# A change to a kernel

A Trainium2 kernel in raw Bass. Each change is traced through the code before it is run; then its result is given, and at the end why.

## The inputs

From the reference program:

~~~python
D_MODEL = 2048
BATCH = 1
SEQ = 256
DEPTH = 2
CHUNK = 64
N_MIXERS = 2
N_A = (DEPTH + 1) // 2
N_B = DEPTH // 2
RMS_EPS = 1e-6
A_HEAD = 64
A_HEADS = D_MODEL // A_HEAD
A_DECAY_LORA = max(32, int(round(1.8 * D_MODEL ** 0.5 / 32)) * 32)
A_AAA_LORA = max(32, int(round(1.8 * D_MODEL ** 0.5 / 32)) * 32)
A_MV_LORA = max(32, int(round(1.3 * D_MODEL ** 0.5 / 32)) * 32)
A_GATE_LORA = max(32, int(round(0.6 * D_MODEL ** 0.8 / 32)) * 32)
A_GN_EPS = A_HEAD * 1e-5
B_HEADS = 16
B_HEAD_DIM = 128
B_KV_RANK = 512
B_IDX_HEADS = 8
B_IDX_DIM = 128
TOPK_MAX = 256
Q_BLOCK = 128
B_Q_W = B_HEADS * B_HEAD_DIM
B_QI_W = B_IDX_HEADS * B_IDX_DIM
B_IN_W = B_Q_W + B_KV_RANK + B_QI_W + B_IDX_DIM + B_IDX_HEADS
B_SCALE = B_HEAD_DIM ** -0.5
B_IDX_W_SCALE = (B_IDX_HEADS ** -0.5) * (B_IDX_DIM ** -0.5)
D_FF = ((8 * D_MODEL // 3 + 255) // 256) * 256
kernel_name = 'hybrid_rwkv7_dsa_adaln_encoder'
~~~

The reference program's inputs, by name, type and shape:

~~~text
x: float32 [1, 256, 2048]
c: float32 [1, 2048]
ada_w: float32 [2, 2048, 12288]
ada_b: float32 [2, 12288]
a_mu: float32 [1, 6, 2048]
a_w_rkv: float32 [1, 3, 2048, 2048]
a_w0: float32 [1, 2048]
a_w1: float32 [1, 2048, 96]
a_w2: float32 [1, 96, 2048]
a_a0: float32 [1, 2048]
a_a1: float32 [1, 2048, 96]
a_a2: float32 [1, 96, 2048]
a_v0: float32 [0, 2048]
a_v1: float32 [0, 2048, 64]
a_v2: float32 [0, 64, 2048]
a_g1: float32 [1, 2048, 256]
a_g2: float32 [1, 256, 2048]
a_k_k: float32 [1, 2048]
a_k_a: float32 [1, 2048]
a_r_k: float32 [1, 32, 64]
a_ln_w: float32 [1, 2048]
a_ln_b: float32 [1, 2048]
a_w_o: float32 [1, 2048, 2048]
b_w_in: float32 [1, 2048, 3720]
b_kv_norm: float32 [1, 512]
b_kidx_norm: float32 [1, 128]
b_w_uk: float32 [1, 16, 128, 512]
b_w_uv: float32 [1, 16, 512, 128]
b_w_o: float32 [1, 2048, 2048]
f_w1: float32 [2, 2048, 5632]
f_w3: float32 [2, 2048, 5632]
f_w2: float32 [2, 5632, 2048]
final_norm: float32 [2048]
~~~

## The kernel

This version passes the check below. Parts that the changes do not touch are left out, as marked.

~~~python
from contextlib import ExitStack
import concourse.bass as bass
from concourse import mybir
P = 128
T = 256
D = 2048
KT = D // P
FF = 5632
FT = FF // P
HD = 64
C = 64
NC = T // C
# ... lines 13 to 38 left out
PROLOGUE_ONLY = ("c_loaded", "rows_loaded", "x_loaded", "set", "ident", "blk", "mask_step", "masks", "sig_c", "silu_c", "x_even",
# ... lines 40 to 264 left out
class Program:
# ... lines 266 to 285 left out
    def s(self, name):
        if name not in self.sems:
            self.sems[name] = self.nc.alloc_semaphore(name)
        return self.sems[name]
    def arm(self, eng, names):
        for name in names:
            eng.sem_inc(self.s(name), 1)
    def layout(self):
# ... lines 294 to 319 left out
        self.ident, self.ones, self.blk = square("ident"), square("ones"), square("blk")
# ... lines 321 to 356 left out
        self.R = []
# ... lines 358 to 364 left out
        for j in range(2):
            b = {}
            for n in ("rho_al", "rho_al_now"):
# ... lines 368 to 370 left out
            for n in ("Xd", "Dd", "A1", "A2", "D2", "X2", "W", "E", "F", "B", "Vt", "Kt", "Bt"):
# ... lines 372 to 375 left out
            for n in ("Rr", "Uu", "S"):
# ... lines 377 to 397 left out
        self.ps = self.ctx.enter_context(nc.psum_tensor("ps", [P, 8, 512], F32))
# ... lines 399 to 430 left out
        last = None
# ... lines 432 to 476 left out
    def prologue(self, first):
        nc, s, ps, I = self.nc, self.s, self.ps, self.i
# ... lines 479 to 494 left out
        with nc.Block() as block:
# ... lines 496 to 508 left out
            def _(pool):
                self.arm(pool, LINEAR_ARMED)
                for t, v in ((self.ident, 0.0), (self.ones, 1.0), (self.blk, 0.0)):
# ... lines 512 to 515 left out
                nc.gpsimd.affine_select(out=self.ident[:], in_=self.ident[:], compare_op=ALU.not_equal, fill=1.0, base=0,
                                        pattern=[[-1, P]], channel_multiplier=1).then_inc(s("ident"), 1)
                pool.wait_ge(s("ident"), 1)
# ... lines 519 to 608 left out
            def _(pe):
                pe.wait_ge(s("ident"), 1)
                pe.wait_ge(s("rows_loaded"), 16 * len(rows))
                for n, (t, r, at) in enumerate(tables):
                    last = nc.tensor.transpose(ps[:, 4 + n // 4, (n % 4) * P:(n % 4) * P + r], self.prow[0:r, t, :],
                                               self.ident[0:r, 0:r])
                last.then_inc(s("rows_turned"), 1)
                pe.wait_ge(s("x_loaded"), 16)
                for n in range(8):
                    if n >= 4:
                        pe.wait_ge(s("x_even") if n % 2 == 0 else s("x_odd"), n // 2 - 1)
                    for mm in range(2):
                        for a in range(2):
                            last = nc.tensor.transpose(ps[:, n % 4, (2 * mm + a) * P:(2 * mm + a + 1) * P],
                                                       self.xin[:, a, (2 * n + mm) * P:(2 * n + mm + 1) * P], self.ident[:])
# ... lines 624 to 804 left out
    def loras(self, following):
        nc, s, ps, I = self.nc, self.s, self.ps, self.i
# ... lines 807 to 817 left out
        with nc.Block() as block:
# ... lines 819 to 858 left out
            def _(pe):
                for n, (units, kt, cols, banks, done) in ((0, ((0, 1), 8, 96, (4,), "lora_w")), (2, ((2, 3, 4, 5), 4, 256, (6, 7), "lora_g")),
                                                         (1, ((6, 7), 8, 96, (5,), "lora_a"))):
                    for u in units:
# ... lines 863 to 867 left out
                        for b, bank in enumerate(banks):
                            width = min(cols, P)
                            for kk in range(kt):
                                last = nc.tensor.matmul(ps[0:width, bank, 0:T], w[:, kk, b * P:b * P + width], self.lmix[n][:, k0 + kk, :],
# ... lines 872 to 899 left out
    def rwkv(self):
        nc, s, ps, R = self.nc, self.s, self.ps, self.R
        H = (slice(0, HD), slice(HD, P))
# ... lines 903 to 934 left out
        with nc.Block() as block:
# ... lines 936 to 975 left out
            def _(act):
                def copy(name, dst, src, scale=1.0):
                    nc.scalar.activation(dst, src, ACT.Copy, scale=scale).then_inc(s(name), 1)
                def prep_v(i):
                    for j in range(2):
                        b = R[j]
                        act.wait_ge(s(f"in_loaded{j}"), i * 16 + 16)
                        act.wait_ge(s("bd_zeroed"), 8)
                        past(act, i, "tok_V")
                        for h in range(2):
                            last = nc.scalar.activation(b["vb"][H[h], :, H[h]], chunks(b["in"][H[h], 2, :]), ACT.Copy)
# ... lines 987 to 1005 left out
                def stage_M(i, post):
                    for j in range(2) if post else ():
                        at(act, i - 1, "Yp", j)
                        at(act, i, "ka", j)
                        nc.scalar.activation(chunks(R[j]["q1"][H[0], :]), bank4(j, 0)[H[0], :, H[0]], ACT.Copy).then_inc(s("y0"), 1)
                    for j in range(2):
                        at(act, i, "M1", j)
                        copy("Pi_end", R[j]["Pi_end"][:, 0:NC], chunks(R[j]["Pi"][:])[:, :, C - 1])
                        copy("rho_al_now", R[j]["rho_al_now"][:].rearrange("p c q n -> p (c q n)"),
                             R[j]["rho_al"][:].rearrange("p c q n -> p (c q n)"))
                    for j in range(2):
                        at(act, i, "tokp_V", j)
                        copy("tok_V", R[j]["Vt"][:], bank4(j, 1))
                    for j in range(2) if post else ():
                        ycsq(i - 1, j)
                    for j in range(2):
                        at(act, i, "tokp_K", j)
                        copy("tok_K", R[j]["Kt"][:], bank4(j, 2))
# ... lines 1024 to 1035 left out
                def stage_N(i, prep):
                    for name, bank, dst in (("D2", 0, "D2"), ("X2", 1, "X2"), ("tok_B", 3, "Bt"), ("D4", 2, "Dd"), ("X4", 3, "Xd"),
                                            ("D8", 1, "D2"), ("T16", 3, "X2"), ("T32", 3, "X2")):
                        for j in range(2):
                            at(act, i, "tokp_B" if name == "tok_B" else name + "p", j)
                            copy(name, R[j][dst][:], bank4(j, bank), -1.0 if name == "tok_B" else 1.0)
# ... lines 1042 to 1052 left out
                def stage_C(i):
                    for c in range(NC):
                        for j in range(2):
                            act.wait_ge(s("Rp"), i * 8 + (2 * c + j + 1))
                            copy("R", R[j]["Rr"][:], ps[:, 4 * j + 2, c * P:(c + 1) * P])
                        if c < NC - 1:
                            for j in range(2):
                                act.wait_ge(s("Sp"), i * 6 + (2 * c + j + 1))
                                nc.scalar.activation(R[j]["S"][:], ps[:, 4 * j + 1, c * P:(c + 1) * P], ACT.Copy,
                                                     scale=R[j]["Pi_end"][:, c:c + 1]).then_inc(s("S"), 1)
# ... lines 1063 to 1072 left out
                for j in range(2):
                    at(act, L - 1, "Yp", j)
                    nc.scalar.activation(chunks(R[j]["q1"][H[0], :]), bank4(j, 0)[H[0], :, H[0]], ACT.Copy).then_inc(s("y0"), 1)
# ... lines 1076 to 1079 left out
            def _(dve):
                def tt(name, out, a, b, op):
                    nc.vector.tensor_tensor(out, a, b, op).then_inc(s(name), 1)
                def col(i, first, j):
                    return self.pv[:, bass.ds(i * 2 + (first + j), 1)]
                def prep_a(i):
                    for j in range(2):
# ... lines 1087 to 1089 left out
                        nc.vector.tensor_scalar(b["q1"][:], b["in"][:, 1, :], col(i, PV_KK, j), None, MUL).then_inc(s("q1"), 1)
# ... lines 1091 to 1095 left out
                def prep_b(i, j):
# ... lines 1097 to 1102 left out
                    nc.vector.tensor_scalar(b["k2"][:], a, col(i, PV_KA, j), self.omka[:, bass.ds(i * 2 + j, 1)], MUL, ADD).then_inc(s("t1"), 1)
# ... lines 1104 to 1107 left out
                    nc.vector.scalar_tensor_tensor(b["bon"][:], r, col(i, PV_RK, j), b["k2"][:], MUL, MUL).then_inc(s("rb"), 1)
# ... lines 1109 to 1115 left out
                def prep_d(i, j):
# ... lines 1117 to 1121 left out
                    past(dve, i, "rho_al_now")
                    past(dve, i, "tokp_B")
                    at(dve, i, "Px", j)
                    for name, dst, x_, y_ in (("al", b["rho_al"][:, :, 0], b["kk"], b["Px"]), ("rho", b["rho_al"][:, :, 1], None, b["Pi"])):
# ... lines 1126 to 1131 left out
                def product(name, dst, x_, y_):
                    for h in range(2):
                        last = nc.vector.tensor_tensor(dst[H[h], :, H[h]], chunks(x_[H[h], :]), chunks(y_[H[h], :]), MUL)
                    last.then_inc(s(name), 1)
                def stage_M(i, post):
                    for j in range(2):
# ... lines 1138 to 1140 left out
                        if post:
                            nc.vector.tensor_copy(chunks(b["q1"][H[1], :]), bank4(j, 0)[H[1], :, H[1]]).then_inc(s("y1"), 1)
                        nc.vector.memset(b["S"][:], 0.0).then_inc(s("S0"), 1)
                    for j in range(2):
                        b = R[j]
                        at(dve, i, "M2", j)
                        tt("B", b["B"][:], wide(j, 2, 0), bc(self.m_B), MUL)
                        tt("F", b["F"][:], wide(j, 2, 1), bc(self.m_F), MUL)
                    for j in range(2):
                        b = R[j]
                        at(dve, i, "M1", j)
                        tt("Xd", b["Xd"][:], wide(j, 0, 0), bc(self.m_Xd), MUL)
                        tt("E", b["E"][:], wide(j, 0, 1), bc(self.m_E), MUL)
                    for j in range(2):
                        b = R[j]
                        if post:
                            centred(i - 1, j)
                        at(dve, i, "Xd", j)
                        tt("P1", b["W"][:], bc(self.ident), b["Xd"][:], SUB)
                    for j in range(2):
                        b = R[j]
                        at(dve, i, "M3", j)
                        tt("Dd", b["Dd"][:], bank4(j, 0), bc(self.m_D), MUL)
                        tt("A1", b["A1"][:], bank4(j, 0), bc(self.m_A1), MUL)
                        tt("A2", b["A2"][:], bank4(j, 0), bc(self.m_A2), MUL)
                def centred(i, j):
                    at(dve, i, "meanp", j)
                    nc.vector.scalar_tensor_tensor(R[j]["kk"][:], ps[:, 4 * j + 3, 0:T], -1.0 / HD, R[j]["q1"][:], MUL, ADD).then_inc(s("yc"), 1)
                def gated(i):
                    for j in range(2):
                        b = R[j]
                        at(dve, i, "rsv", j)
                        tt("yn", b["q1"][:], b["kk"][:], b["Px"][:], MUL)
                    for j in range(2):
                        b = R[j]
                        at(dve, i, "yn", j)
                        nc.vector.tensor_scalar(b["q1"][:], b["q1"][:], col(i, PV_LNW, j), col(i, PV_LNB, j), MUL, ADD).then_inc(s("yln"), 1)
                    for j in range(2):
                        b = R[j]
                        at(dve, i, "yln", j)
                        at(dve, i, "bon_now", j)
                        tt("yb", b["q1"][:], b["q1"][:], b["bon_now"][:], ADD)
                    for j in range(2):
                        b = R[j]
                        at(dve, i, "yb", j)
                        dve.wait_ge(s(f"g_loaded{j}"), i * 16 + 16)
                        tt("yg", b["k2"][:], b["q1"][:], b["g"][:], MUL)
                    for j in range(2):
                        at(dve, i, "yg", j)
                        nc.vector.tensor_copy(self.hid_hi[:, bass.ds(i * 2 + j, 1), :], R[j]["k2"][:].unsqueeze(1)).then_inc(s("y_hi"), 1)
                    for j in range(2):
                        at(dve, i, "y_hi", j)
                        m = bass.ds(i * 2 + j, 1)
                        tt("y_lo", self.hid_lo[:, m, :], R[j]["k2"][:].unsqueeze(1), self.hid_hi[:, m, :].bitcast(F32), SUB)
                def stage_N(i, prep):
                    if prep:
                        prep_a(i + 1)
                    ada_half(dve, i, 9)
                    for name, bank, op, prev in (("P2", 0, ADD, "P1"), ("P3", 0, ADD, "P2"), ("P4", 2, ADD, "P3"), ("Z1", 1, None, None),
                                                 ("W32", 0, SUB, "P4"), ("Z2", 1, None, None), ("W64", 0, SUB, "W32")):
                        for j in range(2):
                            b = R[j]
                            at(dve, i, name + "p", j)
                            if op is None:
                                nc.vector.tensor_copy(b["Xd"][:], bank4(j, bank)).then_inc(s(name), 1)
                            else:
                                at(dve, i, prev, j)
                                tt(name, b["W"][:], b["W"][:], bank4(j, bank), op)
                        if prep and name in ("P2", "P3"):
                            prep_b(i + 1, 0 if name == "P2" else 1)
                        if prep and name == "W32":
                            prep_c(i + 1)
                        for n in {"P3": (10,), "P4": (11, 12), "Z1": (13, 14), "W32": (15,)}.get(name, ()):
                            ada_half(dve, i, n)
                    dve.wait_ge(s("ada_summed"), i + (sums0 + 1))
                    nc.vector.tensor_tensor(self.mod[:, bass.ds(i * 8 + 32, 8)], ps[:, 1, 0:8],
                                            self.pv[:, bass.ds(i * 8 + (PV_ADA + 32), 8)], ADD).then_inc(s("mod_ready"), 1)
                def stage_C(i, prep):
                    for c in range(NC):
                        for j in range(2):
                            dve.wait_ge(s("Up"), i * 8 + (2 * c + j + 1))
                            nc.vector.tensor_copy(R[j]["Uu"][:], ps[:, 4 * j + 3, c * P:(c + 1) * P]).then_inc(s("U"), 1)
                        if prep and c < 2:
                            prep_d(i + 1, c)
                            prep_e(i + 1, c)
                        if prep:
                            for n in ((), (), (0, 1, 2), (3, 4))[c]:
                                ada_half(dve, i + 1, n)
# ... lines 1229 to 1235 stand in the diff
                prep_c(0)
                for j in range(2):
                    prep_d(0, j)
                    prep_e(0, j)
                stage_M(0, False)
                for n in range(9):
                    ada_half(dve, 0, n)
                with dve.Fori(0, L - 1) as i:
                    stage_N(i, True)
                    stage_C(i, True)
                    stage_M(i + 1, True)
                    for n in range(5, 8):
                        ada_half(dve, i + 1, n)
                    gated(i)
                    ada_half(dve, i + 1, 8)
                stage_N(L - 1, False)
                stage_C(L - 1, False)
                for j in range(2):
                    at(dve, L - 1, "Yp", j)
                    nc.vector.tensor_copy(chunks(R[j]["q1"][H[1], :]), bank4(j, 0)[H[1], :, H[1]]).then_inc(s("y1"), 1)
                for j in range(2):
                    centred(L - 1, j)
# ... lines 1258 to 1266 stand in the diff
                        last = nc.tensor.transpose(ps[:, 4 * j + bank, c * P:(c + 1) * P], src[:, c], self.ident[:])
                    last.then_inc(s(name), 1)
                def prep(i):
                    for j in range(2):
                        b = R[j]
                        at(pe, i, "sq", j)
                        nc.tensor.matmul(ps[:, 4 * j + 2, 0:T], self.blk[:], b["kk"][:], start=True, stop=True)
                        at(pe, i, "rb", j)
# ... lines 1275 to 1282 stand in the diff
                def var(i, j):
                    at(pe, i, "ycsq", j)
                    nc.tensor.matmul(ps[:, 4 * j + 3, T:2 * T], self.blk[:], R[j]["rk"][:], start=True, stop=True).then_inc(s("varp"), 1)
                def stage_M(i, post):
                    for j in range(2):
# ... lines 1288 to 1304 stand in the diff
                        turn4("tokp_V", j, 1, R[j]["vb"])
                    for j in range(2):
                        at(pe, i, "F", j)
                        turn4("tokp_K", j, 2, R[j]["ka"])
                    for j in range(2) if post else ():
                        var(i - 1, j)
                steps = (
                    ("D2p", 0, "Xd", "Dd", ("A2",)), ("X2p", 1, "Dd", "Xd", ("tok_V",)), ("tokp_B", 3, "be", None, ()),
                    ("D4p", 2, "X2", "D2", ("D2", "X2", "tok_K")), ("X4p", 3, "D2", "X2", ("tok_B",)),
                    ("P2p", 0, "D2", "W", ("P1",)),
                    ("D8p", 1, "Xd", "Dd", ("D4", "X4")), ("P3p", 0, "Dd", "W", ("P2",)),
                    ("P4p", 2, "D2", "W", ("D8", "P3")),
                    ("T16p", 3, "W", None, ("P4",)), ("Z1p", 1, "A1", "W", ()),
                    ("W32p", 0, "X2", "Xd", ("T16", "Z1")),
                    ("T32p", 3, "W", None, ("W32",)), ("Z2p", 1, "A2", "W", ()),
                    ("W64p", 0, "X2", "Xd", ("T32", "Z2")),
                )
                def stage_N(i, more):
                    for name, bank, lhsT, rhs, needs in steps:
                        for j in range(2):
                            if name == "tokp_B":
                                past(pe, i, "lnv")
                            for n in needs:
                                at(pe, i, n, j)
# ... lines 1329 to 1334 stand in the diff
                    pe.wait_ge(s("ada_added"), i * 8 + 40)
                    for m in range(8):
                        for h in range(2):
                            last = nc.tensor.matmul(ps[:, 1, m:m + 1], self.ada_acc[:, (8 * h + m) * P:(8 * h + m + 1) * P],
                                                    self.ones[:, 0:1], start=h == 0, stop=h == 1)
                    last.then_inc(s("ada_summed"), 1)
                def stage_C(i, more):
                    for c in range(NC):
                        col = slice(c * P, (c + 1) * P)
                        for j in range(2):
                            b = R[j]
                            if c == 0:
                                at(pe, i, "S0", j)
                                at(pe, i, "rho_al_now", j)
                                if more:
# ... lines 1350 to 1380 stand in the diff
                stage_M(0, False)
                with pe.Fori(0, L - 1) as i:
                    stage_N(i, True)
                    stage_C(i, True)
                    stage_M(i + 1, True)
                stage_N(L - 1, False)
                stage_C(L - 1, False)
                for j in range(2):
                    at(pe, L - 1, "y0", j)
                    at(pe, L - 1, "y1", j)
                    mean(L - 1, j)
                for j in range(2):
                    var(L - 1, j)
    def ffn(self, layer, pieces, following):
        I = self.i
        w1, w3 = (I[n][layer].rearrange("(k p) n -> p k n", p=P) for n in ("f_w1", "f_w3"))
        w2 = I["f_w2"][layer]
        runs = ((0, 16), (16, 16), (32, 12))
        phases = []
        for t0, nt in runs:
            def up(i, u, t0=t0):
                q = u % 4
                return (w1 if u < 4 else w3)[:, q * UK:(q + 1) * UK, bass.ds(i * COLS + t0 * P, COLS)], (UK, COLS)
            phases.append((dict(source=up, size=UNIT), nt // 2, UK))
            phases.append((dict(source=self.unit_sources(w2[t0 * P:(t0 + nt) * P], nt // 4), size=nt // 4 * COLS), 4, nt // 4))
        for n, (phase, pairs, kt) in enumerate(phases):
            after = phases[n + 1][0] if n + 1 < len(phases) else following
            if n % 2 == 0:
                prepare = None if n else Normed(self, 6 * layer + 3, 6 * layer + 4)
                self.linear("up", phase, pairs, after, self.act, prepare, Glu(self, pairs), pieces[n])
            else:
                self.linear("down", phase, pairs, after, self.hid, None, AddGated(self, 6 * layer + 5, n == 5),
                            pieces[n], kt)
    def ffn_first(self, layer):
        w1, w3 = (self.i[n][layer].rearrange("(k p) n -> p k n", p=P) for n in ("f_w1", "f_w3"))
        def up(i, u):
            q = u % 4
            return (w1 if u < 4 else w3)[:, q * UK:(q + 1) * UK, bass.ds(i * COLS, COLS)], (UK, COLS)
        return dict(source=up, size=UNIT)
    def index_key(self, following):
        nc, s, ps = self.nc, self.s, self.ps
        s0, p0 = self.split_units, self.pairs
        self.split_units += 8
        self.pairs += 1
        n = 2 * 136
        with nc.Block() as block:
            @block.sync
            def _(sp):
                for u in range(RAW):
                    sp.wait_ge(s("unit_split"), s0 + u + 1)
                    self.load_unit(sp, u, following["source"](0, u))
            @block.scalar
            def _(act):
                for u in range(RAW):
                    self.split_hi(act, 0, u, s0, p0, n)
                act.wait_ge(s("unit_used"), s0 + 8)
                nc.scalar.activation(self.small_beside_proj[:, 0], ps[:, 4:6, T:2 * T], ACT.Copy).then_inc(s("key_small"), 1)
            @block.vector
            def _(dve):
                for u in range(RAW):
                    self.split_lo(dve, 0, u, s0, n)
                dve.wait_ge(s("key_small"), 1)
                nc.vector.tensor_tensor(self.kiw[:], ps[:, 4:6, 0:T], self.small_beside_proj[:, 0], ADD).then_inc(s("kiw"), 1)
            @block.tensor
            def _(pe):
                for u in range(RAW):
                    pe.wait_ge(s("unit_split"), s0 + u + 1)
                    self.multiply(u, 2, 2 * u, KT, 136, ((0, P), (8, 136)), self.act, (4, 5)).then_inc(s("unit_used"), 1)
    def index(self):
        nc, s, ps = self.nc, self.s, self.ps
        width = (P, T)
        jobs = [(qt, h) for h in range(IH) for qt in range(2)]
        barr = (self.barr[:, 0:P], self.barr[:, P:P + T])
        with nc.Block() as block:
            @block.scalar
            def _(act):
                for c in range(5):
                    if c >= 2:
                        act.wait_ge(s("isq_used"), c - 1)
                    src = self.proj[:, 16 + c, :] if c < 4 else self.kiw[:, 0, :]
                    nc.scalar.activation(self.tmp[:, c % 2, :], src, ACT.Square).then_inc(s("isq"), 1)
                for n, (bank, scale, dst) in enumerate(((6, 1.0 / KVR, self.rstd[:]), (7, 1.0 / P, self.tmp[:, 0, :]))):
                    act.wait_ge(s("isq_used"), 5)
                    nc.scalar.activation(dst, ps[:, bank, 0:T], ACT.Ln, scale=scale, bias=self.cst[:, 0:1]).then_inc(s("iln"), 1)
# ... lines 1465 to 1514 left out
            def _(pe):
# ... lines 1516 to 1520 left out
                for qt in range(2):
                    last = nc.tensor.transpose(ps[:, 7, qt * P:(qt + 1) * P], self.kiw[:, 1, qt * P:(qt + 1) * P], self.ident[:])
                last.then_inc(s("wq_turned"), 1)
                for kt in range(2):
                    for c in range(4):
                        pe.wait_ge(s("ckvn"), c + 1)
                        last = nc.tensor.transpose(ps[:, kt, c * P:(c + 1) * P], self.ckvn[:, c, kt * P:(kt + 1) * P], self.ident[:])
# ... lines 1528 to 1534 left out
    def heads(self):
        nc, s, ps, A = self.nc, self.s, self.ps, self.A
        parts = (slice(0, P), slice(P, P + T))
        with nc.Block() as block:
# ... lines 1539 to 1608 left out
            def _(pe):
                with pe.Fori(0, HEADS // 2) as i:
                    def w(name, j):
                        pe.wait_ge(s(name), i * 2 + (j + 1 + one(name)))
                    for j in range(2):
                        pe.wait_ge(s(f"uk_loaded{j}"), i * 16 + 16)
                        pe.wait_ge(s("pT"), i * 2 + 1)
                        for c in range(4):
                            last = nc.tensor.transpose(ps[:, 4 * j, c * P:(c + 1) * P], A[j]["uk"][:, c * P:(c + 1) * P], self.ident[:])
# ... lines 1618 to 1639 left out
                    for j in range(2):
                        w("probs", j)
                        for n, col in enumerate((0, P, 2 * P)):
                            last = nc.tensor.transpose(ps[:, 4 * j, n * P:(n + 1) * P], A[j]["prf"][:, col:col + P], self.ident[:])
# ... lines 1644 to 1651 left out
    def final(self):
        nc, s, ps = self.nc, self.s, self.ps
        n0 = self.norms
        with nc.Block(no_gpsimd_drain=True) as block:
# ... lines 1656 to 1678 left out
            def _(pe):
                self.sum_squares(pe, n0)
                for k in range(KT):
# ... lines 1682 to 1684 left out
                    for a in range(2):
                        last = nc.tensor.transpose(ps[:, k % 4, a * P:(a + 1) * P], self.nt[:, k % 2, a * P:(a + 1) * P], self.ident[:])
# ... lines 1687 to 1776 left out
~~~

## The check

Each version is built for the chip and then run in the instruction-level simulator with its race detector on. The run must end, and the outputs must be finite and agree with the reference within bounds. A version can fail by a data race, a semaphore race, a deadlock, NaN or inf, wrong values, a read of memory that it has not written, or a refusal by the build. The simulator fills memory that was never written with NaN and refuses most reads of bytes that still belong to an earlier tile. The race detector takes semaphore waits and drains, with what follows from them, as order. Queue order serves between TensorE's matmuls and transposes, except in the row-tile case below; on another engine it does not order a compute instruction's write after an earlier compute instruction's read, whatever the distance. It also counts as data races, when nothing orders them, two engines on one PSUM bank and 32-partition quadrant, reads included; two matmuls from different row tiles of one tiling mode into one bank and quadrant; and two Pool instructions in which different Q7 cores both read or both write the same 16 partitions, the cores being counted from each operand's start partition. A wait on an engine's compute instruction covers its earlier compute instructions. Most reads of SBUF or PSUM bytes last written under another tensor's name are refused, padding included.

## Change 1, to the kernel above

~~~diff
--- before.py
+++ after.py
@@ -1229,7 +1229,8 @@
                 for j in range(2):
                     for n in ("rho_al", "be", "ka", "vb"):
                         nc.vector.memset(R[j][n][:], 0.0).then_inc(s("bd_zeroed"), 1)
-                dve.wait_ge(s("bd_zeroed"), 8)
+                nc.vector.memset(ps[:], 0.0).then_inc(s("bd_zeroed"), 1)
+                dve.wait_ge(s("bd_zeroed"), 9)
                 prep_a(0)
                 for j in range(2):
                     prep_b(0, j)
@@ -1258,9 +1259,15 @@
                 gated(L - 1)
             @block.tensor
             def _(pe):
+                def go():
+                    pe.sem_inc(s("go"), 1)
+                def both(o, lhsT, rhs, start=True, stop=True):
+                    for h in H:
+                        last = nc.tensor.matmul(o[h, ..., h], lhsT[h, h], rhs[h, ..., h], start=start, stop=stop, skip_group_check=True)
+                    return last
                 def mm4(name, j, bank, lhsT, rhs):
                     for c in range(NC):
-                        last = nc.tensor.matmul(ps[:, 4 * j + bank, c * P:(c + 1) * P], lhsT[:, c], rhs[:, c], start=True, stop=True)
+                        last = both(ps[:, 4 * j + bank, c * P:(c + 1) * P], lhsT[:, c], rhs[:, c])
                     last.then_inc(s(name), 1)
                 def turn4(name, j, bank, src):
                     for c in range(NC):
@@ -1275,8 +1282,8 @@
                         nc.tensor.matmul(ps[:, 4 * j + 2, T:2 * T], self.blk[:], b["bon"][:], start=True, stop=True).then_inc(s("rbs"), 1)
                 def products(name, i, j, bank, lhsT):
                     for c in range(NC):
-                        last = nc.tensor.matmul(ps[:, 4 * j + bank + c // 2, (c % 2) * 256:(c % 2 + 1) * 256], lhsT[:, c],
-                                                R[j]["rho_al"][:, c].rearrange("p q n -> p (q n)"), start=True, stop=True)
+                        last = both(ps[:, 4 * j + bank + c // 2, (c % 2) * 256:(c % 2 + 1) * 256].rearrange("p (q n) -> p q n", q=2),
+                                    lhsT[:, c], R[j]["rho_al"][:, c])
                     last.then_inc(s(name), 1)
                 def mean(i, j):
                     nc.tensor.matmul(ps[:, 4 * j + 3, 0:T], self.blk[:], R[j]["q1"][:], start=True, stop=True).then_inc(s("meanp"), 1)
@@ -1288,17 +1295,20 @@
                         at(pe, i, "ka", j)
                         if not post:
                             at(pe, i, "bon", j)
+                        go()
                         products("M2", i, j, 2, R[j]["ka"])
                     for j in range(2):
                         if post:
                             past(pe, i, "y0")
                             past(pe, i, "y1")
+                            go()
                         products("M1", i, j, 0, R[j]["be"])
                     for j in range(2) if post else ():
                         at(pe, i, "F", j)
                         mean(i - 1, j)
                     for j in range(2):
                         at(pe, i, "E", j)
+                        go()
                         mm4("M3", j, 0, R[j]["rho_al"][:, :, 0], R[j]["be"])
                     for j in range(2):
                         at(pe, i, "vb", j)
@@ -1329,6 +1339,8 @@
                             if rhs is None:
                                 turn4(name, j, bank, R[j][lhsT])
                             else:
+                                if needs:
+                                    go()
                                 mm4(name, j, bank, R[j][lhsT], R[j][rhs])
                         if more and name == "W32p":
                             prep(i + 1)
@@ -1350,31 +1362,37 @@
                                     at(pe, i + 1, "bon", j)
                             else:
                                 pe.wait_ge(s("S"), i * 6 + (2 * (c - 1) + j + 1))
+                            go()
                             o = ps[:, 4 * j + 2, col]
-                            nc.tensor.matmul(o, b["B"][:, c], b["Vt"][:, c], start=True, stop=False)
-                            nc.tensor.matmul(o, b["rho_al_now"][:, c, 0], b["S"][:], start=False, stop=True).then_inc(s("Rp"), 1)
+                            both(o, b["B"][:, c], b["Vt"][:, c], start=True, stop=False)
+                            both(o, b["rho_al_now"][:, c, 0], b["S"][:], start=False, stop=True).then_inc(s("Rp"), 1)
                         for j in range(2):
                             b = R[j]
                             o = ps[:, 4 * j, col]
                             if c == 0:
                                 at(pe, i, "W64", j)
-                            nc.tensor.matmul(o, b["Vt"][:, c], b["F"][:, c], start=True, stop=False)
-                            nc.tensor.matmul(o, b["S"][:], b["rho_al_now"][:, c, 1], start=False, stop=False)
+                                go()
+                            both(o, b["Vt"][:, c], b["F"][:, c], start=True, stop=False)
+                            both(o, b["S"][:], b["rho_al_now"][:, c, 1], start=False, stop=False)
                             pe.wait_ge(s("R"), i * 8 + (2 * c + j + 1))
-                            nc.tensor.matmul(ps[:, 4 * j + 3, col], b["W"][:, c], b["Rr"][:], start=True, stop=True).then_inc(s("Up"), 1)
+                            go()
+                            both(ps[:, 4 * j + 3, col], b["W"][:, c], b["Rr"][:], start=True, stop=True).then_inc(s("Up"), 1)
                         for j in range(2):
                             b = R[j]
                             if c < NC - 1:
                                 o = ps[:, 4 * j + 1, col]
                                 if c == 0 and j == 0:
                                     pe.wait_ge(s("mod_ready"), i + (sums0 + 1))
-                                nc.tensor.matmul(o, b["Kt"][:, c], b["Vt"][:, c], start=True, stop=False)
-                                nc.tensor.matmul(o, self.ident[:], b["S"][:], start=False, stop=False)
+                                    go()
+                                both(o, b["Kt"][:, c], b["Vt"][:, c], start=True, stop=False)
+                                both(o, self.ident[:], b["S"][:], start=False, stop=False)
                                 pe.wait_ge(s("U"), i * 8 + (2 * c + j + 1))
-                                nc.tensor.matmul(o, b["Bt"][:, c], b["Uu"][:], start=False, stop=True).then_inc(s("Sp"), 1)
+                                go()
+                                both(o, b["Bt"][:, c], b["Uu"][:], start=False, stop=True).then_inc(s("Sp"), 1)
                             else:
                                 pe.wait_ge(s("U"), i * 8 + (2 * c + j + 1))
-                            last = nc.tensor.matmul(ps[:, 4 * j, col], b["Uu"][:], b["E"][:, c], start=False, stop=True)
+                                go()
+                            last = both(ps[:, 4 * j, col], b["Uu"][:], b["E"][:, c], start=False, stop=True)
                             if c == NC - 1:
                                 last.then_inc(s("Yp"), 1)
                 prep(0)
~~~

### Trace

**Step 1. The hunks, in order.**
- DVE start: one new `memset(ps[:], 0.0)` over all 8 PSUM banks, with a ninth increment on `bd_zeroed`. The DVE wait goes from 8 to 9.
- PE helpers: `go()` increments a new semaphore `go`. `both()` replaces a 128x128 matmul by two 64x64 ones on the diagonal blocks. `mm4` uses it.
- `products`: `both` with output and rhs seen as `p q n`. Banks 4j+bank+c//2.
- `stage_M`: `go()` before M2, M1 (post only) and M3.
- `stage_N`: `go()` before each `mm4` whose `needs` is not empty.
- `stage_C`: `both` for R, Y, U and S, with `go()` after the waits. Banks 4j to 4j+3.

**Step 2. Is the memset ordered with other PSUM users?** DVE issues 8 SBUF memsets, then the PSUM memset, then waits for 9 before `prep_a(0)`. PE begins with `prep(0)`, whose first wait is `at(pe, i, "sq", j)`. The producer of `sq` is left out. The printed `prep_a` makes `q1`, and the later printed DVE chain (`t1`, `rb`) follows the wait on 9. ACT waits `bd_zeroed >= 8` and then writes `vb`, which is SBUF; vb's memset is the eighth at the latest. The eight earlier increments come from the same in-order queue as the ninth, so no other increment can meet the value 8 first. The zero is a 4-byte write from VectorE to PSUM, which is legal. The `nc.Block()` before it ends the earlier phase; how it closes is not printed.

**Step 3. Shapes in `both`.** For `mm4`, `o` is [128,128], so `o[h, ..., h]` is [64,64]; `lhsT[h,h]` is [64,64]. For `products`, o becomes [128,2,128] and gives [64,2,64]; rhs `rho_al[:, c]` is [128,2,128] and gives [64,2,64]. Contraction is over partitions 0-63 or 64-127, and output partitions are the same. Row and column tile starts are 0 and 64, both allowed by the Trainium skill's tiling section. The output stays in one bank (256 columns). `H` is defined at the top of `rwkv`. These uses stand behind `ps`, `ident` and `R` slices that exist already.

**Step 4. Do the two row tiles collide in PSUM?** h=0 writes partitions 0-63 (quadrants 0,1) and h=1 writes 64-127 (quadrants 2,3). The skill's PSUM page makes a collision a matter of bank and quadrant, so the pair is clean. Consecutive pairs on one bank keep each quadrant with its own row tile: h=0 never reaches quadrant 2. No collision comes from the tiles.

**Step 5. Accumulation bits.** `start=True` clears the bank on the quadrants written. For R at c=1: `both(o, B, Vt, start=True)` clears quadrants 0,1 and then 2,3 of bank 4j+2. The second `both` has start=False on the same columns and quadrants and adds. Column block c=0 was finished by then. Y at bank 4j: four contributions per c end before the start at c+1, as the last `both` of c is in the third j loop. S at bank 4j+1: Kt·Vt starts, ident·S and Bt·Uu add; `ident[h,h]` is a 64 identity. Sums are complete.

**Step 6. What do the unwritten off-diagonal blocks hold?** Full copies such as `copy(name, R[j][dst][:], bank4(j, bank), ...)` still read all 128x128. After the memset each byte has been written. Bank 4j receives no full-width matmul in this phase, so its off-diagonals stay 0, and `W` adds zeros for P2, P3, W32 and W64. Bank 4j+2 gets full sums from `prep`, but `tokp_K` overwrites it with the transpose of `ka`, zero off the diagonal, before D4p and P4p. Bank 1 gets `ps[:, 1, m:m+1]` sums on all partitions, columns 0-7, and S copies them at rows 64-127. These are finite, and the readers of S take `b["S"]` through `[h, ..., h]` or `[h,h]` only. The y readers take `bank4(j, 0)[H[0], :, H[0]]` and the H[1] block. `turn4` moves off-diagonals only to off-diagonals. No NaN and no wrong value follows.

**Step 7. Does a wait before a pair hold the second tile?** If a wait binds to the h=0 matmul, h=1 in another row tile would not be held by queue order. `go()` stands between, a sequencer instruction that takes the wait before either matmul is dispatched. Places without it: M1 with post False has no wait of its own, and M2's `go()` for j=1 precedes it. Z1p and Z2p have `needs` empty. Z2p reads `W` after W32; that wait was taken by T32p, `("T32p", 3, "W", None, ("W32",))`, a full 128-row transpose with no `go()`. The question is whether h=1 can pass it. Each transpose occupies all row groups, and the tile at row 64 lies inside them, so it is not a disjoint row tile; the skill also says matmuls start and complete in program order. T32p's last transpose for j=1 follows both W32 waits. Z1p after T16p is the same case with P4. This closes, with some dependence on how the detector classes a full-height tile.

**Step 8. Other unguarded pairs in `stage_C`.** c=0: S0, rho_al_now and bon waits, then `go()`; W64 wait, `go()`; R wait, `go()`; mod_ready, `go()`; U wait, `go()`. c=2: the S wait has its `go()`, while Vt·F and Kt·Vt have no wait in front. c=3: the else branch waits U and then `go()`. None is missed.

**Step 9. Bank reuse between full and tiled matmuls.** M2 (banks 2,3) to mean (bank 3): `at(pe, i, "F", j)` comes first. M1 bank 1 to tokp_V: E is awaited. D8p to Z1p in bank 1: P4p awaits D8. Z2p to the ada sums in bank 1: W64p awaits Z2. The ada sums to S: mod_ready. P4p to `prep` in bank 2: T16p awaits P4. `prep(i+1)` to R: bon of i+1. Each has an engine's evacuation between, so nothing rests on queue order across tiles.

**Step 10. Completion and the new semaphore.** `then_inc` sits on h=1 of the last pair; the skill holds that matmuls complete in program order and calls one increment on the last tile sound. `go` is incremented by PE only and no printed line waits on it. A loop trip adds about 57, no threshold depends on it. How many semaphores are allocated in total is left out.

**Step 11. Weighing.** No certain fault was found. The riskiest new access is Z2p's h=1 read of `W` without its own `go()`, closed by T32p's wait on W32 in a full-height transpose. Next is the PSUM memset, closed by `dve.wait_ge(s("bd_zeroed"), 9)`. The forecast is a pass; a data race is the likeliest alternative.

Verdict before the run: it passes the check (chance of passing: 75 in 100).

### Result

The version passed the check. It also gave the right result on a Trainium2 chip.

## Why change 1 passed

A near version read memory that it had not written, or went out of bounds:

~~~text
RuntimeError: Attempt to read data for psum tensor ps (id: 1) accessed memory that's partially uninitialized
~~~

From that version to this one (the hunks that bear on the fault; 7 others are left out):

~~~diff
--- before.py
+++ after.py
@@ -1230,5 +1230,6 @@
                     for n in ("rho_al", "be", "ka", "vb"):
                         nc.vector.memset(R[j][n][:], 0.0).then_inc(s("bd_zeroed"), 1)
-                dve.wait_ge(s("bd_zeroed"), 8)
+                nc.vector.memset(ps[:], 0.0).then_inc(s("bd_zeroed"), 1)
+                dve.wait_ge(s("bd_zeroed"), 9)
                 prep_a(0)
                 for j in range(2):
@@ -1259,4 +1260,6 @@
             @block.tensor
             def _(pe):
+                def go():
+                    pe.sem_inc(s("go"), 1)
                 def both(o, lhsT, rhs, start=True, stop=True):
                     for h in H:
~~~

`both` writes only the two 64x64 diagonal blocks of each 128-column block. Readers such as `copy(name, R[j][dst][:], bank4(j, bank), ...)` and `tt("Dd", b["Dd"][:], bank4(j, 0), bc(self.m_D), MUL)` still read all 128 partitions and columns. In `rwkv` no printed full-width matmul or transpose fills the rest of bank `4 * j`. The prologue's printed transposes into `ps[:, n % 4, ...]` write all of banks 0 to 3, so the bytes never written probably lie in the banks of j = 1.

The line that keeps this right is `nc.vector.memset(ps[:], 0.0)`, completed before `prep_a(0)` by `dve.wait_ge(s("bd_zeroed"), 9)`. The near version waited for 8 and had no PSUM memset. Its message says that a read of `ps` was "partially uninitialized", which is what half-written blocks give. The reader is not named; likely it is a first masked read in `stage_M`, over M2's or M1's output.

The deciding rule comes from the check and its message: a read of PSUM never written is refused.

Later leftovers in off-diagonal blocks are finite and stay there: `both` takes only `lhsT[h, h]` and `rhs[h, ..., h]`, and `turn4` maps off-diagonal blocks to off-diagonal blocks.

The near version also lacked `go()`. Its run stopped on the uninitialized read, so that message shows nothing about a wait that binds to the first of two row tiles. No run of the memset without `go()` is shown.

The trace in hindsight. Step 6 decided it: full copies read whole blocks, and "After the memset each byte has been written"; step 2 supplied the order.

Two counts are false. Step 5, "four contributions per c": Y has three, Vt·F, S·rho_al_now and Uu·E. Step 10, "A loop trip adds about 57": `stage_N` gives 10 names times 2 = 20, `stage_C` 8 + 2 + 8 + 1 + 8 = 27, `stage_M` 6, so 53. Neither touches the finding: Y's contributions still end before the start at c+1, and no printed line waits on `go`.

Step 7 left open how the detector classes a full-height transpose ahead of Z1p and Z2p; the pass shows no report there, and the chip run gave the right result. Step 2 rested partly on the left-out producer of `sq`, and step 10 left the semaphore total open; the build accepted it.

To carry over. When a full matmul is cut into diagonal tiles, list every reader that still takes the whole block, and find who first writes the bytes outside the tiles and which wait orders that write before the first read.
